# A change to a kernel

A Trainium2 kernel in raw Bass. Each change is traced through the code before it is run; then its result is given, and at the end why.

## The inputs

From the reference program:

~~~python
D_MODEL = 1024
BATCH = 1
SEQ = 1024
DEPTH = 1
DEC_BATCH = 8
DEC_SEQ = 4
PAST_LEN = 4096
PAGE_SIZE = 128
MIX_WIDTH = D_MODEL
N_ATT_HEADS = 4
ATT_HEAD_DIM = MIX_WIDTH // (4 * N_ATT_HEADS)
ATT_V_DIM = 2 * ATT_HEAD_DIM
ATT_WIDTH = N_ATT_HEADS * ATT_V_DIM
QK_WIDTH = N_ATT_HEADS * 2 * ATT_HEAD_DIM
CONV_WIDTH = MIX_WIDTH - ATT_WIDTH
CONV_K = 3
PROJ_WIDTH = 2 * QK_WIDTH + ATT_WIDTH + 3 * CONV_WIDTH
NUM_BUCKETS = 32
MAX_DISTANCE = 128
PEER_HEADS = 8
PEER_N_KEYS = 128
PEER_N_EXPERTS = PEER_N_KEYS * PEER_N_KEYS
PEER_TOPK = 16
PEER_KEY_DIM = 256
PEER_HALF = PEER_KEY_DIM // 2
PEER_BLOCK = 128
QUERY_BLOCK = 128
LN_EPS = 1e-5
DEEPNORM_ALPHA = (2.0 * DEPTH) ** 0.25
DEEPNORM_BETA = (8.0 * DEPTH) ** -0.25
kernel_name = "hybrid_diffattn_shortconv_peer_decode_step"
~~~

The reference program's inputs, by name, type and shape:

~~~text
x_prompt: float32 [1, 1024, 1024]
x_sample: float32 [8, 4, 1024]
cache_k: float32 [1, 320, 128, 4, 2, 64]
cache_v: float32 [1, 320, 128, 4, 128]
state_conv: float32 [1, 8, 2, 512]
page_table: int32 [8, 32]
c_prompt: float32 [1, 1024]
c_sample: float32 [8, 1024]
rel_bias: float32 [32, 4]
w_ada: float32 [1, 1024, 6144]
b_ada: float32 [1, 6144]
w_in: float32 [1, 1024, 3072]
lambda_q1: float32 [1, 64]
lambda_k1: float32 [1, 64]
lambda_q2: float32 [1, 64]
lambda_k2: float32 [1, 64]
subln_w: float32 [1, 128]
conv_w: float32 [1, 3, 512]
w_out: float32 [1, 1024, 1024]
ln1_g: float32 [1, 1024]
ln1_b: float32 [1, 1024]
w_pq: float32 [1, 1024, 2048]
sub_keys: float32 [1, 8, 2, 128, 128]
peer_u: float32 [1, 16384, 1024]
peer_v: float32 [1, 16384, 1024]
ln2_g: float32 [1, 1024]
ln2_b: float32 [1, 1024]
~~~

## The kernel

This version passes the check below. Parts that the changes do not touch are left out, as marked.

~~~python
import math
from contextlib import ExitStack
import numpy as np
import concourse.bass as bass
from concourse import mybir
F32 = mybir.dt.float32
U32 = mybir.dt.uint32
I32 = mybir.dt.int32
ALU = mybir.AluOpType
ACT = mybir.ActivationFunctionType
AX = mybir.AxisListType.X
ds = bass.ds
P = 128
D = 1024
KD = D // P
SEQ = 1024
TILES = SEQ // P
NB, NT = 8, 4
NS = NB * NT
NC = 1 + NB
H, DH, DV = 4, 64, 128
AW = H * DV
PAGES = 32
POOL = 320
# ... lines 25 to 34 left out
BANK = 512
# ... lines 36 to 41 left out
def take(eng, sem, n=1):
    eng.wait_ge(sem, n)
    eng.sem_inc(sem, -n)
class Steps:
    def __init__(self, eng, sem):
        self.eng, self.sem, self.n = eng, sem, 0
# ... lines 48 to 50 left out
    def done(self):
        self.eng.wait_ge(self.sem, self.n)
    def reset(self):
        if self.n:
            self.done()
            self.eng.sem_inc(self.sem, -self.n)
            self.n = 0
    def tell(self, *sems):
        self.done()
        for s in sems:
            self.eng.sem_inc(s, 1)
def flat(ap):
    return ap.rearrange("p a n -> p (a n)")
def over(ap, n):
    return ap.unsqueeze(2).to_broadcast([ap.shape[0], ap.shape[1], n])
def build(nc, A):
    with ExitStack() as top:
# ... lines 68 to 75 left out
        def sbuf(stack, name, shape, dt=F32):
            return stack.enter_context(nc.sbuf_tensor("sb_" + name, shape, dt))
        psum = top.enter_context(nc.psum_tensor("psum", [P, 8, BANK], F32))
# ... lines 79 to 82 left out
        ident = sbuf(top, "ident", [P, P])
# ... lines 84 to 89 left out
        with ExitStack() as mid:
# ... lines 91 to 93 left out
            o_att = sbuf(mid, "o_att", [P, TILES + 1, AW])
            o_convT = sbuf(mid, "o_convT", [P, H, SEQ + NS])
# ... lines 96 to 108 left out
def condition(nc, A, sem, sbuf, psum, mod_dram, ident, sel, ones, modT, lam, eps, **_):
    NBLK, SL = 12, 3
    with ExitStack() as st:
# ... lines 112 to 126 left out
        with nc.Block() as block:
            @block.sync
            def _(sp):
                sp.dma_start(c[0:1, :], A["c_prompt"]).then_inc(consts, 16)
                sp.dma_start(c[1:NC, :], A["c_sample"]).then_inc(consts, 16)
                sp.dma_start(ident[:], A["const_ident"]).then_inc(consts, 16)
# ... lines 133 to 135 left out
                with sp.Fori(0, NBLK // SL) as i:
                    for u in range(SL):
                        take(sp, w_free[u])
                        sp.dma_start(w[:, u], w_v[:, :, ds((i * SL + u) * BANK, BANK)]).then_inc(w_land[u], 16)
                        sp.dma_start(b[:, u, :], A["b_ada"][:, ds((i * SL + u) * BANK, BANK)]).then_inc(w_land[u], 16)
# ... lines 141 to 144 left out
            def _(act):
# ... lines 146 to 148 left out
                nc.scalar.copy(cT[:], psum[:, 2, 0:KD * NC].rearrange("p (k c) -> p k c", k=KD)).then_inc(cT_sbuf, 1)
                with act.Fori(0, NBLK // 6) as i:
                    for n in range(6):
                        take(act, m_psum[n % 2])
                        act.sem_inc(w_free[n % SL], 1)
                        nc.scalar.copy(mod[:, ds((i * 6 + n) * BANK, BANK)], psum[0:NC, n % 2, :]).then_inc(m_free[n % 2], 1)
# ... lines 155 to 212 left out
def project(nc, A, sem, sbuf, psum, ident, modT, qT, kT, v, o_convT, **_):
    with ExitStack() as outer, ExitStack() as st:
# ... lines 215 to 233 left out
        def tiles(eng, body):
            with eng.Fori(0, TILES // 2) as i:
                for u in range(2):
                    body(u, i * 2 + u)
            body(0, None)
        with nc.Block() as block:
            @block.sync
            def _(sp):
                sp.dma_start(w[:, :, 0:2 * AW], w_v[:, :, 0:2 * AW]).then_inc(S["w_land"], 16)
                sp.dma_start(w[:, :, 2 * AW:3 * AW], w_v[:, :, 2 * AW:3 * AW]).then_inc(S["w_land"], 16)
                def body(u, t):
                    take(sp, D2["x_free"][u])
                    if t is None:
                        sp.dma_start(x[0:NS, u, :], xs).then_inc(D2["x_land"][u], 16)
                    else:
                        sp.dma_start(x[:, u, :], flat(x_t[:, ds(t, 1), :])).then_inc(D2["x_land"][u], 16)
# ... lines 250 to 255 left out
                def body(u, t):
                    n = NS if t is None else P
                    take(pe, D2["x_land"][u], 16)
                    take(pe, D2["xT_free"][0])
                    for k in range(KD):
                        ins = nc.tensor.transpose(psum[:, k // 4, (k % 4) * P:(k % 4) * P + n],
                                                  x[0:n, u, k * P:(k + 1) * P], ident[0:n, 0:n])
                    ins.then_inc(D2["xT_ready"][0], 1)
                    take(pe, D2["hT_ready"][u])
                    for j in range(3):
                        take(pe, D2["proj_free"][0])
                        for k in range(KD):
                            ins = nc.tensor.matmul(psum[0:n, 2 + j, :], hTt[:, u, k, 0:n], w[:, k, j * AW:(j + 1) * AW],
                                                   start=(k == 0), stop=(k == KD - 1))
                        ins.then_inc(D2["proj_ready"][0], 1)
                    take(pe, D2["qk_ready"][u])
                    take(pe, D2["qkT_free"][0])
                    for j in range(2 * H):
                        ins = nc.tensor.transpose(psum[:, 5 + j // 4, (j % 4) * P:(j % 4) * P + n],
                                                  qk[0:n, u, j * P:(j + 1) * P], ident[0:n, 0:n])
                    ins.then_inc(D2["qkT_psum"][0], 1)
                tiles(pe, body)
            @block.scalar
            def _(act):
# ... lines 280 to 282 left out
                def body(u, t):
                    n = NS if t is None else P
                    at = SEQ if t is None else t * P
                    for j in range(3):
                        take(act, D2["proj_ready"][0])
                        if j == 0:
                            take(act, D2["stored"][u], 32)
                        if j < 2:
                            step(nc.scalar.copy(qk[0:n, u, j * AW:(j + 1) * AW], psum[0:n, 2 + j, :]))
                        else:
                            step(nc.scalar.copy(vo[0:n, u, :], psum[0:n, 2 + j, :]))
                        step.tell(D2["proj_free"][0])
                        if j == 1:
                            act.sem_inc(D2["qk_ready"][u], 1)
                    if t is None:
                        act.dma_start(ks_out, qk[0:NS, u, AW:2 * AW]).then_inc(D2["stored"][u], 16)
                        act.dma_start(vs_out, vo[0:NS, u, :]).then_inc(D2["stored"][u], 16)
                        step(nc.scalar.copy(v[0:NS, TILES, :], vo[0:NS, u, :]))
                    else:
                        act.dma_start(flat(k_out[:, ds(t, 1), :]), qk[:, u, AW:2 * AW]).then_inc(D2["stored"][u], 16)
                        act.dma_start(flat(v_out[:, ds(t, 1), :]), vo[:, u, :]).then_inc(D2["stored"][u], 16)
                        step(nc.scalar.copy(flat(v[:, ds(t, 1), :]), vo[:, u, :]))
                    take(act, D2["qkT_psum"][0])
                    src = psum[:, 5:7, :].rearrange("p b (h n) -> p b h n", h=H)
                    step(nc.scalar.mul(qT[:, :, ds(at, n)], src[:, 0, :, 0:n], DH ** -0.5))
                    step(nc.scalar.copy(kT[:, :, ds(at, n)], src[:, 1, :, 0:n]))
                    step.tell(D2["qkT_free"][0])
                    step.reset()
# ... lines 311 to 319 left out
                def body(u, t):
                    take(dve, D2["xT_ready"][0])
                    if t is not None:
                        for k in range(KD):
                            src = psum[:, k // 4, (k % 4) * P:(k % 4 + 1) * P]
                            step(nc.vector.tensor_scalar(hTt[:, u, k, :], src, modT[:, 1, k, 0:1], modT[:, 0, k, 0:1],
                                                         ALU.mult, ALU.add))
                        step.tell(D2["hT_ready"][u], D2["xT_free"][0], D2["x_free"][u])
                        step(nc.vector.tensor_copy(hT[:, :, ds(t * P, P)], hTt[:, u]))
                    else:
                        for k in range(KD):
                            src = psum[:, k // 4, (k % 4) * P:(k % 4) * P + NS].rearrange("p (b t) -> p b t", t=NT)
                            dst = hTt[:, u, k, 0:NS].rearrange("p (b t) -> p b t", t=NT)
                            step(nc.vector.tensor_tensor(dst, src, over(modT[:, 1, k, 1:NC], NT), ALU.mult))
                        step.done()
                        for k in range(KD):
                            dst = hTt[:, u, k, 0:NS].rearrange("p (b t) -> p b t", t=NT)
                            step(nc.vector.tensor_tensor(dst, dst, over(modT[:, 0, k, 1:NC], NT), ALU.add))
                        step.tell(D2["hT_ready"][u], D2["xT_free"][0])
                        step(nc.vector.tensor_copy(hT[:, :, SEQ:SEQ + NS], hTt[:, u, :, 0:NS]))
                    step.reset()
                tiles(dve, body)
        st.close()
        conv(nc, A, sem, sbuf, psum, hT, o_convT)
def conv(nc, A, sem, sbuf, psum, hT, o_convT):
    with ExitStack() as st:
# ... lines 346 to 364 left out
        with nc.Block() as block:
            @block.sync
            def _(sp):
# ... lines 368 to 373 left out
                with sp.Fori(0, H) as c:
                    for j in range(3):
                        take(sp, free[j])
                        sp.dma_start(w[:, j], w_v[:, :, ds(c * P + COL[j], P)]).then_inc(land[j], 16)
# ... lines 378 to 400 left out
            def _(act):
                with act.Fori(0, H) as c:
                    for part, (at, n) in enumerate(PARTS):
# ... lines 404 to 408 left out
                        nc.scalar.copy(gc[:, at:at + n], where(part, 0)).then_inc(gc_ready, 1)
            @block.vector
            def _(dve):
# ... lines 412 to 417 left out
                with dve.Fori(0, H) as c:
# ... lines 419 to 444 left out
                    step(nc.vector.tensor_copy(zslast[:, ds(c, 1)].rearrange("p a b r -> p (a b) r"), zs[:, :, NT:NT + 2]))
                    step.reset()
                dve.sem_inc(last_ready, 1)
def prompt_attention(nc, A, sem, sbuf, psum, toep_dram, ident, ones, lam, qT, kT, v, o_att, **_):
    with ExitStack() as st:
# ... lines 450 to 452 left out
        bias = sbuf(st, "bias_now", [P, H, SEQ])
        e = sbuf(st, "scores", [P, 2, 2, SEQ])
        wgt = sbuf(st, "weights", [P, SEQ])
        wT = sbuf(st, "weightsT", [P, TILES, P])
        mx, nmx = sbuf(st, "row_max", [P, 2, 2]), sbuf(st, "neg_max", [P, 2, 2])
        z, rz = sbuf(st, "row_sum", [P, 2, 2]), sbuf(st, "row_scale", [P, 2])
        names = ("staged_pe staged_dve stage_free s_ready s_free e_ready p_ready w_ready w_free wT_psum wT_free wT_ready "
                 "o_ready o_free").split()
        T = {n: sem("at_" + n) for n in names}
        dve_c, act_c, pool_c = sem("at_dve"), sem("at_act"), sem("at_pool")
        def tiles(eng, body):
            for nb in (1, 2):
                with eng.Fori(0, TILES // 2) as i:
                    body(i + (nb - 1) * (TILES // 2), nb)
        with nc.Block() as block:
            @block.gpsimd
            def _(pool):
                step = Steps(pool, pool_c)
                def body(t, nb):
                    take(pool, T["stage_free"])
                    step(nc.gpsimd.tensor_copy(q_now[:], qT[:, :, ds(t * P, P)]))
                    step(nc.gpsimd.tensor_copy(bias[:, :, 0:nb * BANK], strip[:, :, ds(SEQ - t * P, nb * BANK)]))
                    step.tell(T["staged_pe"], T["staged_dve"])
                    step.reset()
                tiles(pool, body)
            @block.tensor
            def _(pe):
# ... lines 480 to 482 left out
                pe.sem_inc(T["o_free"], 1)
                def scores(h, nb):
                    take(pe, T["s_free"])
                    for m in range(2):
                        for b in range(nb):
                            ins = nc.tensor.matmul(psum[:, 2 * m + b, :], q_now[m * DH:(m + 1) * DH, h, :],
                                                   kT[m * DH:(m + 1) * DH, h, b * BANK:(b + 1) * BANK], start=True, stop=True)
                    ins.then_inc(T["s_ready"], 1)
                def values(h, nb):
                    take(pe, T["w_ready"])
                    take(pe, T["wT_free"])
                    for j in range(4 * nb):
                        ins = nc.tensor.transpose(psum[:, 4 + j // 4, (j % 4) * P:(j % 4 + 1) * P],
                                                  wgt[:, j * P:(j + 1) * P], ident[:])
                    ins.then_inc(T["wT_psum"], 1)
                    take(pe, T["wT_ready"])
                    if h == 0:
                        take(pe, T["o_free"])
                    for j in range(4 * nb):
                        ins = nc.tensor.matmul(psum[:, 6, h * DV:(h + 1) * DV], wT[:, j, :], v[:, j, h * DV:(h + 1) * DV],
# ... lines 503 to 505 left out
                def body(t, nb):
                    take(pe, T["staged_pe"])
                    scores(0, nb)
                    for h in range(H):
                        if h + 1 < H:
                            scores(h + 1, nb)
                        values(h, nb)
                tiles(pe, body)
            @block.vector
            def _(dve):
                step = Steps(dve, dve_c)
                dve.sem_inc(T["stage_free"], 1)
                def biased(h, nb):
                    take(dve, T["s_ready"])
                    u = h % 2
                    for m in range(2):
                        step(nc.vector.tensor_tensor_reduce(
                            e[:, u, m, 0:nb * BANK], flat(psum[:, 2 * m:2 * m + nb, :]), bias[:, h, 0:nb * BANK], 1.0, MASKED,
                            ALU.add, ALU.max, mx[:, u, m:m + 1]))
                    step.done()
                    step(nc.vector.tensor_scalar(nmx[:, u, :], mx[:, u, :], -1.0, None, ALU.mult))
# ... lines 527 to 529 left out
                def combined(h, nb):
# ... lines 531 to 534 left out
                    step(nc.vector.tensor_tensor(rz[:, 1:2], rz[:, 1:2], lam[:, 1:2], ALU.mult))
                    step.done()
                    step(nc.vector.tensor_scalar(e[:, u, 1, 0:nb * BANK], e[:, u, 1, 0:nb * BANK], rz[:, 1:2], None, ALU.mult))
                    step.done()
                    take(dve, T["w_free"])
                    step(nc.vector.scalar_tensor_tensor(out=wgt[:, 0:nb * BANK], in0=e[:, u, 0, 0:nb * BANK], scalar=rz[:, 0:1],
                                                        in1=e[:, u, 1, 0:nb * BANK], op0=ALU.mult, op1=ALU.add))
                    step.tell(T["w_ready"])
                def body(t, nb):
                    take(dve, T["staged_dve"])
                    biased(0, nb)
                    for h in range(H):
                        if h + 1 < H:
                            biased(h + 1, nb)
                        combined(h, nb)
                    step.reset()
                tiles(dve, body)
            @block.scalar
            def _(act):
                step = Steps(act, act_c)
                def exps(h, nb):
                    take(act, T["e_ready"])
                    u = h % 2
                    for m in range(2):
                        step(nc.scalar.activation(e[:, u, m, 0:nb * BANK], e[:, u, m, 0:nb * BANK], ACT.Exp,
                                                  bias=nmx[:, u, m:m + 1], accum_out=z[:, u, m:m + 1]))
                    step.tell(T["p_ready"])
                def turned(h, nb):
                    take(act, T["wT_psum"])
                    act.sem_inc(T["w_free"], 1)
                    step(nc.scalar.copy(wT[:, 0:4 * nb, :].rearrange("p j n -> p (j n)"), flat(psum[:, 4:4 + nb, :])))
                    step.tell(T["wT_ready"], T["wT_free"])
                def body(t, nb):
                    exps(0, nb)
                    for h in range(H):
                        if h + 1 < H:
                            exps(h + 1, nb)
                        turned(h, nb)
                    take(act, T["o_ready"])
                    step(nc.scalar.copy(flat(o_att[:, ds(t, 1), :]), psum[:, 6, :]))
                    step.tell(T["o_free"])
                    step.reset()
                tiles(act, body)
def toeplitz(nc, A, sem, sbuf, psum, toep_dram, strip):
    with ExitStack() as st:
# ... lines 580 to 585 left out
        cuts = [(a, min(BANK, TOEP - a)) for a in range(0, TOEP, BANK)]
        with nc.Block() as block:
# ... lines 588 to 600 left out
            def _(pe):
                pe.wait_ge(wide, 1)
                pe.wait_ge(land, 32)
                for h in range(H):
                    if h >= 2:
                        pe.wait_ge(ev, h - 1)
                    for n, (a, w) in enumerate(cuts):
# ... lines 608 to 618 left out
            def _(act):
                for h in range(H):
                    act.wait_ge(ps, h + 1)
                    f = psum[:, 4 * (h % 2):4 * (h % 2) + 4, :].rearrange("p b n -> p (b n)")[:, 0:TOEP]
                    nc.scalar.copy(rows[:, h, :], f).then_inc(ev, 1)
def sample_attention(nc, A, sem, sbuf, psum, ident, lam, qT, kT, v, o_att, **_):
    R = H * 2 * NT
    CH = 4
    NCH = PAGES // CH
    WROW = 2 + AW + NB * R
    with ExitStack() as st:
        pt = sbuf(st, "page_table", [1, NB * PAGES], I32)
        kp = sbuf(st, "k_pages", [P, 2, CH, AW])
        vp = sbuf(st, "v_pages", [P, 2, CH, AW])
        kpT = sbuf(st, "k_pagesT", [P, 2, H, CH * P])
# ... lines 634 to 642 left out
        vb = sbuf(st, "v_new", [NT, NB, AW])
        vb_now = sbuf(st, "v_new_now", [NT, AW])
        sc = sbuf(st, "scores_s", [R, PAST + NT])
        pT = sbuf(st, "probsT", [P, PAGES + 1, R])
# ... lines 647 to 650 left out
        om = sbuf(st, "o_masked", [R, AW])
        zero = sbuf(st, "zeros_s", [R, NS + AW])
        T = {n: sem("sa_" + n) for n in
             ("tab small q_ready bias_psum setup k_free0 k_free1 k_land0 k_land1 v_free0 v_free1 v_land0 v_land1 "
              "kT_act kT_dve kT_done_act kT_done_dve kT_free_act kT_free_dve s_ready s_free s_copied q_now max_ready "
              "exp_ready z_ready pT_psum pT_ready pT_free o_psum om_ready om_free sum_ready").split()}
        dve_c, act_c = sem("sa_dve"), sem("sa_act")
        EXPS, VSLOT = NCH // 2, 3
        def exp_cols(p):
            return slice(p * 2 * BANK, (p + 1) * 2 * BANK + (NT if p == EXPS - 1 else 0))
        def samples(eng, body):
            body(0, None)
            with eng.Fori(0, NB - 1) as i:
                body(i + 1, i)
            body(None, NB - 1)
        with nc.Block() as block:
            @block.sync
            def _(sp):
                sp.dma_start(pt[:], A["page_table"].rearrange("(a b) n -> a (b n)", a=1)).then_inc(T["tab"], 16)
                sp.dma_start(rel[0:BUCKETS, :], A["rel_bias"]).then_inc(T["small"], 16)
                sp.dma_start(hot[:], A["const_tail"]).then_inc(T["small"], 16)
                sp.dma_start(rows[:], A["const_rows"]).then_inc(T["small"], 16)
                for b in range(NB):
                    sp.dma_start(vb[:, b, :], v[b * NT:(b + 1) * NT, TILES, :]).then_inc(T["small"], 16)
                sp.wait_ge(T["tab"], 16)
                cache_k = A["cache_k"][0].rearrange("g p h m d -> g p (h m d)")
                cache_v = A["cache_v"][0].rearrange("g p h d -> g p (h d)")
# ... lines 678 to 687 stand in the diff
                            load(cache_k, kp, "k", b, c)
                        if prev is not None and c >= NCH // 2:
                            for j in range(2):
                                load(cache_v, vp, "v", prev, 2 * (c - NCH // 2) + j)
                samples(sp, body)
            @block.tensor
            def _(pe):
# ... lines 695 to 709 left out
                def turn_keys(c):
                    u = c % 2
                    take(pe, T[f"k_land{u}"], 16 * CH)
                    for h in range(H):
                        who = "act" if h % 2 else "dve"
                        take(pe, T[f"kT_free_{who}"])
                        for g in range(CH):
                            ins = nc.tensor.transpose(psum[:, h, g * P:(g + 1) * P], kp[:, u, g, h * P:(h + 1) * P], ident[:])
# ... lines 718 to 726 left out
                def score_new(b):
                    take(pe, T["s_free"])
                    for h in range(H):
                        ins = nc.tensor.matmul(psum[0:R, 4, 0:NT], q_now[:, h, :], kT[:, h, ds(b * NT + SEQ, NT)],
                                               start=(h == 0), stop=(h == H - 1))
                    ins.then_inc(T["s_ready"], 1)
                def turn_probs(g):
# ... lines 734 to 736 left out
                    for j in range(8 if g < EXPS else 1):
# ... lines 738 to 740 left out
                        ins = nc.tensor.transpose(psum[0:n, 5, col:col + R], ex[:, at:at + n], ident[0:R, 0:R])
                    ins.then_inc(T["pT_psum"], 1)
                def values(c):
                    take(pe, T[f"v_land{c % 2}"], 16 * CH)
                    if c % 2 == 0:
                        take(pe, T["pT_ready"])
                    for g in range(CH):
                        ins = nc.tensor.matmul(psum[0:R, 7, :], pT[:, c * CH + g, :], vp[:, c % 2, g, :],
                                               start=(c == 0 and g == 0), stop=False)
                    ins.then_inc(T[f"v_free{c % 2}"], 1)
                def body(b, prev):
                    if b is not None:
                        take(pe, T["q_now"])
                        turn_keys(0)
                    for c in range(NCH):
                        if b is not None:
                            if c + 1 < NCH:
                                turn_keys(c + 1)
                            score(c)
                        if prev is not None:
                            if 1 <= c <= EXPS + 1:
                                turn_probs(c - 1)
                            if VSLOT <= c < VSLOT + NCH // 2:
                                values(2 * (c - VSLOT))
                                values(2 * (c - VSLOT) + 1)
                            if c == VSLOT + NCH // 2 - 1:
                                take(pe, T["pT_ready"])
                                nc.tensor.matmul(psum[0:R, 7, :], pT[0:NT, PAGES, :], vb_now[:],
                                                 start=False, stop=True).then_inc(T["o_psum"], 1)
                    if b is not None:
                        score_new(b)
                    if prev is not None:
                        take(pe, T["om_ready"])
                        nc.tensor.matmul(psum[0:NS, 6, :], comb[:], om[:], start=False, stop=False,
                                         skip_group_check=True).then_inc(T["om_free"], 1)
# ... lines 776 to 780 left out
            def _(act):
                step = Steps(act, act_c)
                act.wait_ge(T["setup"], 1)
                def copy_keys(c):
                    for h in (1, 3):
# ... lines 786 to 788 left out
                        step(nc.scalar.copy(kpT[:, c % 2, h, :], psum[:, h, :]))
                        step.tell(T["kT_done_act"], T["kT_free_act"])
                def body(b, prev):
                    if b is not None:
                        copy_keys(0)
                    for c in range(NCH):
                        if b is not None and c + 1 < NCH:
                            copy_keys(c + 1)
                        if prev is not None and c < EXPS:
                            if c == 0:
                                take(act, T["max_ready"])
                            s = exp_cols(c)
                            step(nc.scalar.activation(ex[:, s], sc[:, s], ACT.Exp, bias=nmx[:], accum_out=z[:, c:c + 1]))
                            step.tell(*([T["exp_ready"]] + ([T["z_ready"]] if c == EXPS - 1 else [])))
                        if b is not None:
                            take(act, T["s_ready"])
                            step(nc.scalar.activation(sc[:, c * BANK:(c + 1) * BANK], psum[0:R, 4, :], ACT.Identity, bias=far[:]))
                            step.tell(T["s_free"], T["s_copied"])
                    if b is not None:
                        take(act, T["s_ready"])
                        step(nc.scalar.activation(sc[:, PAST:PAST + NT], psum[0:R, 4, 0:NT], ACT.Identity, bias=far[:]))
                        step.tell(T["s_free"], T["s_copied"])
                    step.reset()
                samples(act, body)
                act.wait_ge(T["sum_ready"], 1)
                nc.scalar.copy(o_att[0:NS, TILES, :], psum[0:NS, 6, :]).then_inc(act_c, 1)
                act.wait_ge(act_c, 1)
            @block.vector
            def _(dve):
# ... lines 818 to 827 left out
                for h in range(H):
                    for m in range(2):
                        part = slice(m * DH, (m + 1) * DH)
                        r = h * 2 * NT + m * NT
                        step(nc.vector.tensor_copy(q_all[part, :, h, r:r + NT],
                                                   qT[part, h, SEQ:SEQ + NS].rearrange("p (b t) -> p b t", t=NT)))
# ... lines 834 to 838 left out
                step(nc.vector.tensor_scalar(coef[:], rows[:, 1:2], lam[0:R, 1:2], rows[:, 0:1], ALU.mult, ALU.add))
                step.tell(T["setup"], T["setup"])
                step.reset()
                mask, combs = rows[:, 2:2 + AW], rows[:, 2 + AW:].rearrange("p (b n) -> p b n", b=NB)
# ... lines 843 to 847 left out
                def body(b, prev):
                    if b is not None:
                        step(nc.vector.tensor_copy(q_now[:], q_all[:, ds(b, 1)].rearrange("p a h r -> p (a h) r")))
                        step.tell(T["q_now"])
                        copy_keys(0)
                    if prev is not None:
                        step(nc.vector.tensor_copy(vb_now[:], vb[:, ds(prev, 1), :].rearrange("p a n -> p (a n)")))
                    for c in range(NCH):
                        if b is not None and c + 1 < NCH:
                            copy_keys(c + 1)
                        if b is not None:
                            take(dve, T["s_copied"])
                            if c < NCH - 1:
                                step(nc.vector.tensor_reduce(mxs[:, c:c + 1], sc[:, c * BANK:(c + 1) * BANK], AX, ALU.max))
                        if prev is not None and 1 <= c <= EXPS + 1:
# ... lines 863 to 867 left out
                            else:
                                step(nc.vector.tensor_copy(pT[0:NT, PAGES, :], psum[0:NT, 5, 0:R]))
                            step.tell(T["pT_ready"], T["pT_free"])
                        if prev is not None and c == EXPS + 1:
                            take(dve, T["z_ready"])
                            step(nc.vector.tensor_reduce(rz[:], z[:], AX, ALU.add))
# ... lines 874 to 876 left out
                            step(nc.vector.tensor_tensor(rz[:], rz[:], coef[:], ALU.mult))
                            step.done()
                            take(dve, T["om_free"])
                            step(nc.vector.tensor_scalar(comb[:], combs[:, ds(prev, 1), :].rearrange("p a n -> p (a n)"),
                                                         rz[:], None, ALU.mult))
                    if prev is not None:
                        take(dve, T["o_psum"])
                        step(nc.vector.tensor_tensor(om[:], psum[0:R, 7, :], mask, ALU.mult))
                        step.tell(T["om_ready"])
                    if b is not None:
                        take(dve, T["s_copied"])
                        step(nc.vector.tensor_tensor(sc[:, PAST - P:], sc[:, PAST - P:], tail[:], ALU.add))
                        step.done()
                        step(nc.vector.tensor_reduce(mxs[:, NCH - 1:NCH], sc[:, (NCH - 1) * BANK:], AX, ALU.max))
# ... lines 891 to 893 left out
                        step(nc.vector.tensor_scalar(nmx[:], mx[:], -1.0, None, ALU.mult))
                        step.tell(T["max_ready"])
                    step.reset()
# ... lines 897 to 899 left out
def bcast_rows(nc, psum, bank, lhsT, row_ap):
    for n in range(2):
        ins = nc.tensor.matmul(psum[:, bank + n, :], lhsT, row_ap[:, n * BANK:(n + 1) * BANK], start=True, stop=True)
    return ins
def mix(nc, A, sem, sbuf, psum, x1_dram, h2_dram, mod_dram, gate2, ident, sel, ones, eps, o_att, o_convT, **_):
    with ExitStack() as st:
        w = sbuf(st, "w_out", [P, KD, D])
        mod = sbuf(st, "mod_rest", [NC, 4 * D])
        gate = sbuf(st, "gate1", [P, 2, D])
        sc2, sh2 = sbuf(st, "scale2", [P, 2, D]), sbuf(st, "shift2", [P, 2, D])
        lnr = sbuf(st, "ln1_rows", [1, 2, D])
        lng = sbuf(st, "ln1", [P, 2, D])
# ... lines 912 to 921 stand in the diff
        h2 = sbuf(st, "h2_out", [P, 2, D])
        bn, ag, sd = sbuf(st, "bn1", [P, 2, 6]), sbuf(st, "ag1", [P, 2]), sbuf(st, "sd1", [P, 1])
# ... lines 924 to 929 stand in the diff
        h2_t = h2_dram[0:SEQ, :].rearrange("(t p) d -> p t d", p=P)
# ... lines 931 to 941 stand in the diff
                sp.dma_start(lnr[:, 0, :], A["ln1_g"]).then_inc(T["small"], 16)
                sp.dma_start(lnr[:, 1, :], A["ln1_b"]).then_inc(T["small"], 16)
                sp.dma_start(subr[:], A["subln_w"]).then_inc(T["small"], 16)
                sp.dma_start(mod[:], mod_dram[:, GATE1 * D:]).then_inc(T["small"], 16)
                sp.dma_start(w[:], A["w_out"][0].rearrange("(k p) n -> p k n", p=P)).then_inc(T["w_land"], 16)
                def body(u, t):
                    take(sp, T[f"x_free{u}"])
                    if t is None:
# ... lines 950 to 973 stand in the diff
                for n, (lhsT, row, _) in enumerate(ROWS):
                    if n >= 2:
                        take(pe, T["rows_free"])
                    bcast_rows(nc, psum, 4 + 2 * (n % 2), lhsT, row).then_inc(T["rows_psum"], 1)
# ... lines 978 to 998 stand in the diff
                for n in range(len(ROWS) + 1):
                    take(act, T["rows_psum"])
                    if n < len(ROWS):
                        step(nc.scalar.copy(ROWS[n][2], flat(psum[:, 4 + 2 * (n % 2):6 + 2 * (n % 2), :])))
                    else:
                        step(nc.scalar.mul(sub[:], psum[:, 4, 0:DV], 1.0 - LAM_INIT))
                    step.tell(T["rows_free"])
                step.tell(T["rows_ready"])
# ... lines 1007 to 1020 stand in the diff
                    take(act, T[f"x1_ready{u}"])
                    if t is None:
                        for g in range(P // NS):
                            rows = slice(SEQ + g * NS, SEQ + (g + 1) * NS)
                            act.dma_start(x1_dram[rows, :], x1[0:NS, u, :]).then_inc(T[f"stored{u}"], 16)
                            act.dma_start(h2_dram[rows, :], h2[0:NS, u, :]).then_inc(T[f"stored{u}"], 16)
                    else:
# ... lines 1028 to 1048 stand in the diff
                    take(dve, T["rt_ready"])
                    step(nc.vector.reciprocal(rt[0:n, :], rt[0:n, :]))
# ... lines 1051 to 1062 stand in the diff
                                                        op0=ALU.mult, op1=ALU.add))
                    step.tell(T[f"x_free{u}"])
                    for c in range(2):
                        step(nc.vector.bn_stats(bn[0:n, c, :], t1[0:n, c * BANK:(c + 1) * BANK]))
                    step.done()
                    step(nc.vector.bn_aggr(ag[0:n, :], bn[0:n].rearrange("p a b -> p (a b)")))
                    step.tell(T["var_ready"])
                    take(dve, T["sd_ready"])
                    step(nc.vector.reciprocal(sd[0:n, :], sd[0:n, :]))
                    step.done()
                    step(nc.vector.tensor_scalar(t1[0:n, :], t1[0:n, :], ag[0:n, 0:1], sd[0:n, :], ALU.subtract, ALU.mult))
                    step.done()
                    step(nc.vector.tensor_tensor(t1[0:n, :], t1[0:n, :], lng[0:n, 0, :], ALU.mult))
                    step.done()
                    take(dve, T[f"stored{u}"], 32)
                    step(nc.vector.tensor_tensor(x1[0:n, u, :], t1[0:n, :], lng[0:n, 1, :], ALU.add))
                    step.done()
                    s = int(t is None)
                    step(nc.vector.tensor_tensor(h2[0:n, u, :], x1[0:n, u, :], sc2[0:n, s, :], ALU.mult))
                    step.done()
# ... lines 1083 to 1089 stand in the diff
    USES = SEL // RING
    with ExitStack() as st:
        w = sbuf(st, "w_pq", [P, KD, HP * P])
        subT = sbuf(st, "sub_keysT", [P, HP, PK])
        ring = sbuf(st, "ring", [P, RING, 2 * D])
        stage = sbuf(st, "index_stage", [P, 4, GROUP], U32)
        e_all = sbuf(st, "experts", [P, TILES + 1, SEL], U32)
        g_all = sbuf(st, "gates", [P, TILES + 1, SEL])
# ... lines 1098 to 1115 left out
        T = {n: sem("pr_" + n) for n in
             ("w_land consts rows_psum rows_free rows_ready sub_psum sub_free setup_pe "
              "hsel_land hsel_free_pe hsel_free_act hsel_now hT_psum hT_ready qp_psum qp_ready qT_psum qT_ready sc_psum sc_ready sc_free "
              "e_ready staged hcur_ready hcur_free dots_ready dots_free diag_ready diag_free f_psum f_free f_ready "
              "gx_ready gx_done g_ready var_ready sd_ready y_ready y_stored xres_land xres_free w_free").split()}
# ... lines 1121 to 1127 left out
        def run(eng, expert, select, finish=lambda t, c: None, tidy=lambda: None):
# ... lines 1129 to 1139 left out
            with eng.Fori(1, TILES - 1) as t:
                beside(t, t - 1, t + 1)
            beside(TILES - 1, TILES - 2, None)
            beside(None, TILES - 1, "none")
# ... lines 1144 to 1146 left out
        def index(t):
            return TILES if t is None else t
        def groups_of(t):
            return GROUPS // COPIES if t is None else GROUPS
        with nc.Block() as block:
            @block.sync
            def _(sp):
# ... lines 1154 to 1159 left out
                def select(t, c):
                    if c == 0:
                        take(sp, T["hsel_free_pe"])
                        take(sp, T["hsel_free_act"])
                        sp.dma_start(h_sel[:], flat(h2_t[:, ds(index(t), 1), :])).then_inc(T["hsel_land"], 16)
                def store(t):
# ... lines 1166 to 1168 left out
                    else:
                        sp.dma_start(flat(y_t[:, ds(t, 1), :]), f[:]).then_inc(T["y_stored"], 16)
                def residual(t):
                    take(sp, T["xres_free"])
                    sp.dma_start(x_res[:], flat(x1_t[:, ds(index(t), 1), :])).then_inc(T["xres_land"], 16)
# ... lines 1174 to 1176 left out
                with sp.Fori(0, TILES - 2) as i:
# ... lines 1178 to 1181 left out
                store(TILES - 2)
                residual(TILES - 1)
                store(TILES - 1)
# ... lines 1185 to 1188 left out
            def _(pool):
                step = Steps(pool, pool_c)
                def expert(t, c):
# ... lines 1192 to 1195 left out
                    for s in range(GROUP):
                        take(pool, slot_free[(c * GROUP + s) % RING])
                        if s == 0:
                            src = e_all[:, ds(index(t), 1), c * GROUP:(c + 1) * GROUP]
                            step(nc.gpsimd.tensor_copy(stage[:, c % 4, :], flat(src)))
# ... lines 1201 to 1205 left out
                run(pool, expert, lambda t, c: None, tidy=step.reset)
            @block.tensor
            def _(pe):
# ... lines 1209 to 1216 left out
                for j in range(HP):
                    ins = nc.tensor.transpose(psum[:, 4 + j // 4, (j % 4) * PK:(j % 4 + 1) * PK], qT[:, j, :], ident[:])
# ... lines 1219 to 1221 left out
                def expert(t, c):
# ... lines 1223 to 1227 left out
                    for s in range(GROUP):
                        take(pe, T["diag_ready"])
                        slot = (c * GROUP + s) % RING
                        for n in range(2):
                            ins = nc.tensor.matmul(psum[:, n, :], diag[:, c % 2, s, :], ring[:, slot, D + n * BANK:D + (n + 1) * BANK],
# ... lines 1233 to 1237 left out
                def select(t, c):
                    if c == 0:
                        take(pe, T["hsel_land"], 16)
                        for k in range(KD):
                            ins = nc.tensor.transpose(psum[:, 2 + k // 4, (k % 4) * P:(k % 4 + 1) * P], h_sel[:, k * P:(k + 1) * P], ident[:])
                        ins.then_inc(T["hT_psum"], 1)
                    elif c <= 8:
# ... lines 1245 to 1247 left out
                        for k in range(4 * half, 4 * half + 4):
                            ins = nc.tensor.matmul(psum[:, 4 + n, :], hT[:, k, :], w[:, k, n * BANK:(n + 1) * BANK],
# ... lines 1250 to 1252 left out
                    elif c in (9, 10):
# ... lines 1254 to 1258 left out
                        for j in range(8):
                            hp = (c - 9) * 8 + j
                            ins = nc.tensor.transpose(psum[:, 2 + j // 4, (j % 4) * P:(j % 4 + 1) * P], sc[:, hp, :], ident[:])
# ... lines 1262 to 1270 left out
            def _(act):
                step = Steps(act, act_c)
                act.wait_ge(T["rows_psum"], 1)
                step(nc.scalar.copy(lng[:, 0], flat(psum[:, 0:2, :])))
                step(nc.scalar.copy(lng[:, 1], flat(psum[:, 2:4, :])))
                step(nc.scalar.copy(subT[:].rearrange("p j n -> p (j n)"), flat(psum[:, 4:8, :])))
                step.tell(T["rows_ready"], T["hsel_free_act"])
                step.reset()
                def expert(t, c):
# ... lines 1280 to 1282 left out
                    if c == 0:
                        take(act, T["hcur_free"])
                        take(act, T["g_ready"])
                        step(nc.scalar.copy(h_cur[:], h_sel[:]))
# ... lines 1287 to 1291 left out
                    for s in range(GROUP):
                        k = c * GROUP + s
                        step(nc.scalar.activation(wgt[:, u, s:s + 1], act_g[:, u, s:s + 1], ACT.Copy,
                                                  scale=g_all[:, ds(index(t), 1), k:k + 1].rearrange("p a b -> p (a b)")))
                    step.done()
                    take(act, T["diag_free"])
                    for s in range(GROUP):
                        nc.scalar.activation(diag[:, u, s, :], (fold if t is None else ident)[:], ACT.Copy,
                                             scale=wgt[:, u, s:s + 1]).then_inc(T["diag_ready"], 1)
                    if c == last:
# ... lines 1302 to 1304 left out
                        step(nc.scalar.copy(f[:], flat(psum[:, 0:2, :])))
                        step.tell(T["f_ready"], T["f_free"])
                def select(t, c):
                    if c == 0:
                        take(act, T["hT_psum"])
                        act.sem_inc(T["hsel_free_pe"], 1)
                        step(nc.scalar.copy(hT[:].rearrange("p k n -> p (k n)"), flat(psum[:, 2:4, :])))
                        step.tell(T["hT_ready"])
                    elif c in (2, 4, 6, 8):
# ... lines 1314 to 1317 left out
                        step(nc.scalar.copy(sc[:, 4 * n:4 * n + 4, :].rearrange("p j n -> p (j n)"), psum[:, 4 + n, :]))
# ... lines 1319 to 1506 left out
    for name, shape in _OUTS.items():
# ... lines 1508 to 1511 left out
~~~

## The check

Each version is built for the chip and then run in the instruction-level simulator with its race detector on. The run must end, and the outputs must be finite and agree with the reference within bounds. A version can fail by a data race, a semaphore race, a deadlock, NaN or inf, wrong values, a read of memory that it has not written, or a refusal by the build. The simulator fills memory that was never written with NaN and refuses most reads of bytes that still belong to an earlier tile.

## Change 1, to the kernel above

~~~diff
--- before.py
+++ after.py
@@ -678,10 +678,11 @@
                 def load(cache, slots, x, b, c):
                     u = c % 2
                     take(sp, T[f"{x}_free{u}"])
-                    with sp.Fori(0, CH) as g:
-                        page = sp.value_load(pt[0:1, ds(g + (b * PAGES + c * CH), 1)], min_val=0, max_val=POOL - 1)
-                        sp.dma_start(slots[:, u, ds(g, 1), :].rearrange("p a n -> p (a n)"),
-                                     cache[ds(page, 1)].rearrange("a p n -> (a p) n")).then_inc(T[f"{x}_land{u}"], 16)
+                    pages = [sp.value_load(pt[0:1, ds(b * PAGES + (c * CH + g), 1)], min_val=0, max_val=POOL - 1)
+                             for g in range(CH)]
+                    for g, page in enumerate(pages):
+                        sp.dma_start(slots[:, u, g, :], cache[ds(page, 1)].rearrange("a p n -> (a p) n"))\
+                            .then_inc(T[f"{x}_land{u}"], 16)
                 def body(b, prev):
                     for c in range(NCH):
                         if b is not None:
@@ -912,10 +913,10 @@
         subr = sbuf(st, "subln_row", [1, DV])
         sub = sbuf(st, "subln", [P, DV])
         x = sbuf(st, "x_res", [P, 2, D])
-        o_now = sbuf(st, "o_now", [P, AW])
-        c_now = sbuf(st, "oc_now", [P, H, P])
+        o_now = sbuf(st, "o_now", [P, 2, AW])
+        c_now = sbuf(st, "oc_now", [P, 2, H, P])
         sq = sbuf(st, "o_sq", [P, AW])
-        oT = sbuf(st, "oT", [P, H, P])
+        oT = sbuf(st, "oT", [P, 2, H, P])
         ss, rt = sbuf(st, "ss", [P, H]), sbuf(st, "rt", [P, H])
         t1 = sbuf(st, "t1", [P, D])
         x1 = sbuf(st, "x1_out", [P, 2, D])
@@ -924,6 +925,7 @@
         T = {n: sem("mx_" + n) for n in
              ("w_land small rows_psum rows_free staged o_free x_land0 x_land1 x_free0 x_free1 ss_ready rt_ready on_ready "
               "oT_psum oT_ready mix_psum mix_free var_ready sd_ready rows_ready x1_ready0 x1_ready1 stored0 stored1").split()}
+        TURN = (0, 5)
         dve_c, act_c, pool_c = sem("mx_dve"), sem("mx_act"), sem("mx_pool")
         x_t = A["x_prompt"][0].rearrange("(t p) d -> p t d", p=P)
         x1_t = x1_dram[0:SEQ, :].rearrange("(t p) d -> p t d", p=P)
@@ -931,11 +933,18 @@
         ROWS = [(sel[:, s], mod[:, (kind - GATE1) * D:(kind - GATE1 + 1) * D], dst[:, s])
                 for kind, dst in ((GATE1, gate), (SCALE2, sc2), (SHIFT2, sh2), (GATE2, gate2)) for s in range(2)]
         ROWS += [(ones[0:1, :], lnr[:, j, :], lng[:, j]) for j in range(2)]
-        def tiles(eng, body):
-            with eng.Fori(0, TILES // 2) as i:
+        def tiles(eng, ahead, rest):
+            ahead(0, 0)
+            with eng.Fori(0, TILES // 2 - 1) as i:
                 for u in range(2):
-                    body(u, i * 2 + u)
-            body(0, None)
+                    ahead(1 - u, i * 2 + (u + 1))
+                    rest(u, i * 2 + u)
+            for t in (TILES - 2, TILES - 1):
+                ahead(1 - t % 2, t + 1 if t + 1 < TILES else None)
+                rest(t % 2, t)
+            rest(0, None)
+        def nothing(u, t):
+            pass
         with nc.Block() as block:
             @block.sync
             def _(sp):
@@ -950,24 +959,24 @@
                         sp.dma_start(x[0:NS, u, :], A["x_sample"].rearrange("b t d -> (b t) d")).then_inc(T[f"x_land{u}"], 16)
                     else:
                         sp.dma_start(x[:, u, :], flat(x_t[:, ds(t, 1), :])).then_inc(T[f"x_land{u}"], 16)
-                tiles(sp, body)
+                tiles(sp, nothing, body)
             @block.gpsimd
             def _(pool):
                 step = Steps(pool, pool_c)
                 def body(u, t):
                     take(pool, T["o_free"])
                     if t is None:
-                        step(nc.gpsimd.tensor_copy(o_now[0:NS, :], o_att[0:NS, TILES, :]))
-                        step(nc.gpsimd.tensor_copy(c_now[:, :, 0:NS], o_convT[:, :, SEQ:SEQ + NS]))
+                        step(nc.gpsimd.tensor_copy(o_now[0:NS, u, :], o_att[0:NS, TILES, :]))
+                        step(nc.gpsimd.tensor_copy(c_now[:, u, :, 0:NS], o_convT[:, :, SEQ:SEQ + NS]))
                     else:
-                        step(nc.gpsimd.tensor_copy(o_now[:], flat(o_att[:, ds(t, 1), :])))
-                        step(nc.gpsimd.tensor_copy(c_now[:], o_convT[:, :, ds(t * P, P)]))
+                        step(nc.gpsimd.tensor_copy(o_now[:, u, :], flat(o_att[:, ds(t, 1), :])))
+                        step(nc.gpsimd.tensor_copy(c_now[:, u], o_convT[:, :, ds(t * P, P)]))
                     step.tell(T["staged"])
                     step.reset()
-                tiles(pool, body)
+                tiles(pool, body, nothing)
             @block.tensor
             def _(pe):
-                pe.sem_inc(T["o_free"], 1)
+                pe.sem_inc(T["o_free"], 2)
                 pe.sem_inc(T["x_free0"], 1)
                 pe.sem_inc(T["x_free1"], 1)
                 pe.wait_ge(T["small"], 64)
@@ -978,21 +987,23 @@
                 take(pe, T["rows_free"])
                 nc.tensor.matmul(psum[:, 4, 0:DV], ones[0:1, :], subr[:], start=True, stop=True).then_inc(T["rows_psum"], 1)
                 pe.wait_ge(T["w_land"], 16)
-                def body(u, t):
+                def turn(u, t):
                     n = NS if t is None else P
                     take(pe, T["on_ready"])
                     for h in range(H):
-                        ins = nc.tensor.transpose(psum[:, 0, h * P:h * P + n], sq[0:n, h * P:(h + 1) * P], ident[0:n, 0:n])
+                        ins = nc.tensor.transpose(psum[:, TURN[u], h * P:h * P + n], sq[0:n, h * P:(h + 1) * P], ident[0:n, 0:n])
                     ins.then_inc(T["oT_psum"], 1)
+                def product(u, t):
+                    n = NS if t is None else P
                     take(pe, T["mix_free"])
                     take(pe, T["oT_ready"])
                     for k in range(KD):
-                        lhsT = oT[:, k, 0:n] if k < H else c_now[:, k - H, 0:n]
+                        lhsT = oT[:, u, k, 0:n] if k < H else c_now[:, u, k - H, 0:n]
                         for c in range(2):
-                            ins = nc.tensor.matmul(psum[0:n, 1 + c, :], lhsT, w[:, k, c * BANK:(c + 1) * BANK],
+                            ins = nc.tensor.matmul(psum[0:n, 1 + 2 * u + c, :], lhsT, w[:, k, c * BANK:(c + 1) * BANK],
                                                    start=(k == 0), stop=(k == KD - 1))
                     ins.then_inc(T["mix_psum"], 1)
-                tiles(pe, body)
+                tiles(pe, turn, product)
             @block.scalar
             def _(act):
                 step = Steps(act, act_c)
@@ -1007,14 +1018,16 @@
                 act.sem_inc(T["stored0"], 32)
                 act.sem_inc(T["stored1"], 32)
                 step.reset()
-                def body(u, t):
+                def ahead(u, t):
                     n = NS if t is None else P
                     take(act, T["ss_ready"])
                     step(nc.scalar.activation(rt[0:n, :], ss[0:n, :], ACT.Sqrt, bias=eps[0:n, :], scale=1.0 / DV))
                     step.tell(T["rt_ready"])
                     take(act, T["oT_psum"])
-                    step(nc.scalar.copy(oT[:, :, 0:n], psum[:, 0, :].rearrange("p (h n) -> p h n", h=H)[:, :, 0:n]))
+                    step(nc.scalar.copy(oT[:, u, :, 0:n], psum[:, TURN[u], :].rearrange("p (h n) -> p h n", h=H)[:, :, 0:n]))
                     step.tell(T["oT_ready"])
+                def rest(u, t):
+                    n = NS if t is None else P
                     take(act, T["var_ready"])
                     step(nc.scalar.activation(sd[0:n, :], ag[0:n, 1:2], ACT.Sqrt, bias=eps[0:n, :]))
                     step.tell(T["sd_ready"])
@@ -1028,21 +1041,21 @@
                         act.dma_start(flat(x1_t[:, ds(t, 1), :]), x1[:, u, :]).then_inc(T[f"stored{u}"], 16)
                         act.dma_start(flat(h2_t[:, ds(t, 1), :]), h2[:, u, :]).then_inc(T[f"stored{u}"], 16)
                     step.reset()
-                tiles(act, body)
+                tiles(act, ahead, rest)
                 act.wait_ge(T["stored0"], 32 * (P // NS))
                 act.wait_ge(T["stored1"], 32)
             @block.vector
             def _(dve):
                 step = Steps(dve, dve_c)
-                dve.sem_inc(T["mix_free"], 1)
+                dve.sem_inc(T["mix_free"], 2)
                 dve.wait_ge(T["rows_ready"], 1)
                 step(nc.vector.tensor_scalar(sc2[:], sc2[:], 1.0, None, ALU.add))
                 step.reset()
-                def body(u, t):
+                def ahead(u, t):
                     n = NS if t is None else P
                     take(dve, T["staged"])
                     for h in range(H):
-                        o = o_now[0:n, h * DV:(h + 1) * DV]
+                        o = o_now[0:n, u, h * DV:(h + 1) * DV]
                         step(nc.vector.tensor_tensor_reduce(sq[0:n, h * DV:(h + 1) * DV], o, o, 1.0, 0.0, ALU.mult, ALU.add,
                                                             ss[0:n, h:h + 1]))
                     step.tell(T["ss_ready"])
@@ -1051,12 +1064,14 @@
                     step.done()
                     for h in range(H):
                         s = slice(h * DV, (h + 1) * DV)
-                        step(nc.vector.scalar_tensor_tensor(out=sq[0:n, s], in0=o_now[0:n, s], scalar=rt[0:n, h:h + 1],
+                        step(nc.vector.scalar_tensor_tensor(out=sq[0:n, s], in0=o_now[0:n, u, s], scalar=rt[0:n, h:h + 1],
                                                             in1=sub[0:n, :], op0=ALU.mult, op1=ALU.mult))
                     step.tell(T["on_ready"])
+                def rest(u, t):
+                    n = NS if t is None else P
                     take(dve, T["mix_psum"])
                     dve.sem_inc(T["o_free"], 1)
-                    step(nc.vector.tensor_tensor(t1[0:n, :], flat(psum[0:n, 1:3, :]), gate[0:n, int(t is None), :], ALU.mult))
+                    step(nc.vector.tensor_tensor(t1[0:n, :], flat(psum[0:n, 1 + 2 * u:3 + 2 * u, :]), gate[0:n, int(t is None), :], ALU.mult))
                     step.tell(T["mix_free"])
                     take(dve, T[f"x_land{u}"], 16)
                     step(nc.vector.scalar_tensor_tensor(out=t1[0:n, :], in0=x[0:n, u, :], scalar=ALPHA, in1=t1[0:n, :],
@@ -1083,7 +1098,7 @@
                     step(nc.vector.tensor_tensor(h2[0:n, u, :], h2[0:n, u, :], sh2[0:n, s, :], ALU.add))
                     step.tell(T[f"x1_ready{u}"])
                     step.reset()
-                tiles(dve, body)
+                tiles(dve, ahead, rest)
 def peer(nc, A, sem, sbuf, psum, x1_dram, h2_dram, ident, ones, eps, gate2, **_):
     GROUPS = SEL // GROUP
     COPIES = P // NS
~~~

### Trace

1. The diff in order.
 - `load`: a runtime `Fori` over CH=4 becomes four `value_load`s, then four DMAs. It touches `pt`, `kp`/`vp` and the `k_land`/`v_land` semaphores.
 - `mix` buffers: `o_now`, `c_now` and `oT` get two slots. `sq`, `ss`, `rt`, `t1`, `sd` and `ag` stay single.
 - `TURN = (0, 5)` names the transpose banks. The product moves to banks 1-2 (u=0) and 3-4 (u=1).
 - `tiles` now takes `ahead` and `rest`, with `ahead(0, 0)` before the `Fori` and a trip count of 3.
 - sync uses `rest` only, gpsimd `ahead` only. Tensor, scalar and vector are split in two.
 - `o_free` and `mix_free` start at 2.

2. `load`. Does any page go to a wrong slot? For c=5, g=2 the index is `b*32 + 22` and the slot is `slots[:, 1, 2, :]`, as before. One `take` of the free semaphore covers four DMAs, each adding 16, and the reader takes `16 * CH` = 64, so only the full count passes. `pt` is loaded once behind `wait_ge(T["tab"], 16)`. Four register values are now live together; no printed line gives a register limit. No fault shows.

3. Tile order. `ahead(0,0)`; then for i=0: ahead(1,1), rest(0,0), ahead(0,2), rest(1,1); i=1 covers ahead 3 and 4 with rest 2 and 3; i=2 covers ahead 5 and 6 with rest 4 and 5. The tail is ahead(1,7), rest(0,6), ahead(0,None), rest(1,7), rest(0,None). Each tile appears once per half and slot parity agrees.

4. `o_free` and the staged slots. Pool takes 1 for tile 0 and 1 for tile 1 from the initial 2. Tile 2 reuses slot 0 and needs `dve.sem_inc(T["o_free"], 1)` in rest(0), after `take(dve, T["mix_psum"])`. By then product(0) has read `c_now` slot 0, and ahead(0) on Vector has finished with `o_now` slot 0. The slots close. Pool's `body` ends in `step.reset()`, so its counter is balanced.

5. PSUM. Can setup banks 4-7 still be in use when bank 5 or 4 is written? turn(0) needs `on_ready`, Vector starts after `rows_ready`, and ScalarE tells that after its last row copy. Turn(2) rewrites bank 0 only after product(0) took `oT_ready`, which follows ScalarE's copy. Product(2) rewrites banks 1-2 after a third `mix_free`, sent when Vector's read in rest(0) is done. At most the pair 1-2 is read while 3-4 is written. The banks are separated.

6. `oT` slot 0 is rewritten in ScalarE ahead(2) after `oT_psum` for tile 2. TensorE issues those transposes after product(0), and the Trainium skill's TensorE page has matmuls start and complete in program order. That reuse is ordered.

7. `sq`, still single. Vector in `ahead` first writes it by `tensor_tensor_reduce(sq[0:n, h * DV:(h + 1) * DV], o, o, ...)`, then rewrites it normalised and does `step.tell(T["on_ready"])`. TensorE reads it in `turn` after `take(pe, T["on_ready"])`. The old body next ran `take(dve, T["mix_psum"])`, which put the following tile's write behind the transposes. Does anything replace that wait?
 - Tile 2: Vector's ahead(2) follows rest(0), which took mix_psum of product(0). TensorE ran turn(0), turn(1), product(0), so turn(1) has finished. Ordered.
 - Tile 5, a middle trip: ahead(5) follows rest(3), hence product(3), hence turn(4). Ordered. The last, ahead(None), follows rest(6), after turn(7). Ordered.
 - Tile 1: Vector runs ahead(0) and then ahead(1), with no rest between. After telling `on_ready` for tile 0 its next lines are `take(dve, T["staged"])` and the write to `sq`. `staged` for tile 1 comes from Pool, whose second `o_free` unit was given at the start. Nothing in that chain depends on turn(0).
 So Vector's write of tile 1's squares into `sq[0:128, 0:128]` and onward meets TensorE's four transposes reading `sq` for tile 0. Both are released by the same `on_ready` point. No semaphore runs from those transposes to that write: `oT_psum` is taken by ScalarE alone, and `rt_ready` is taken only after the four square writes. The accesses are unordered on every schedule.

8. `ss` and `rt`. Vector's ahead(1) writes `ss` after `rt_ready` of tile 0, so ScalarE's read is done. ScalarE rewrites `rt` after `ss_ready` of tile 1, which Vector tells after tile 0's products. These close.

9. The step counters across the runtime loop. `ahead` holds no `step.reset()`; `rest` ends with one. Vector's ahead(0) takes 4 + 1 + 4 = 9 steps, so the loop is entered with n=9 (after the setup `reset`), and the first traced wait inside is for 13. At the end of the body n and the semaphore are 0. Does trip 2 meet the same value? Four reductions bring the semaphore to 4, while the emitted `wait_ge` still asks 13. ScalarE likewise enters with 2 and would wait for 3 while holding 1. The body of `Steps.__call__` is left out, but `done` waits on `self.n` and `reset` clears it, so the constant is fixed at build time. The second trip cannot proceed.

10. Which comes first? The `sq` conflict falls in the first trip, between tiles 0 and 1, with Vector writing right behind the `on_ready` signal. The stuck counter is met only when the loop starts its second trip, at ahead for tile 3. Both are certain from the printed lines, and the race is earlier. The forecast is a data race on `sq` between VectorE's tile 1 write and TensorE's tile 0 transposes, with a deadlock behind it had the run continued.

Verdict before the run: it fails with a data race (chance of passing: 3 in 100).

### Result

The version failed with a data race.

~~~text
RaceCondition: Single-core race (core 0)
WRITE(sb_o_sq) without proper synchronization with prior op READ(sb_o_sq) which is PE instruction #3152, but this WRITE is only synchronized with PE instructions through #3151.
Prior Instruction I-6080 :  PE Matmult out=[dt.float32@psum_set:[[4096, 128], [1, 128]]] in=[dt.float32@sb_ident_set:[[128, 128], [1, 128]], dt.float32@sb_o_sq_set:[[512, 128], [1, 128]]] start_tensor_calc=True stop_tensor_calc=True is_transpose=True tile_size=(128, 128) tile_position=(0, 0) 
Current Instruction I-6442 : DVE TENSOR_TENSOR_REDUCE out=[dt.float32@sb_o_sq_set:[[512, 128], [1, 128]], dt.float32@sb_ss_set:[[4, 128], [1, 1]]] in=[dt.float32@sb_o_now_set+512:[[1024, 128], [1, 128]], dt.float32@sb_o_now_set+512:[[1024, 128], [1, 128]], 0, 1] isa_opcode=174 verify=True op_name=TENSOR_TENSOR_REDUCE rd1_en=True subdim=0 shape=CustomDveShape.TTSS imm2=0.0 row=1 perf_max=0 stateful=False 
~~~

## Trying a fix

Step 7 found this: the message's DVE TENSOR_TENSOR_REDUCE WRITE of sb_o_sq, reading sb_o_now+512 (slot 1, tile 1), is ordered only through PE #3151, before transpose #3152. Two `sq` slots supply separation. Step 9's carried step counts on Vector and ScalarE are mended by resets ending `ahead`.

~~~diff
--- before.py
+++ after.py
@@ -916,5 +916,5 @@
         o_now = sbuf(st, "o_now", [P, 2, AW])
         c_now = sbuf(st, "oc_now", [P, 2, H, P])
-        sq = sbuf(st, "o_sq", [P, AW])
+        sq = sbuf(st, "o_sq", [P, 2, AW])
         oT = sbuf(st, "oT", [P, 2, H, P])
         ss, rt = sbuf(st, "ss", [P, H]), sbuf(st, "rt", [P, H])
@@ -992,5 +992,5 @@
                     take(pe, T["on_ready"])
                     for h in range(H):
-                        ins = nc.tensor.transpose(psum[:, TURN[u], h * P:h * P + n], sq[0:n, h * P:(h + 1) * P], ident[0:n, 0:n])
+                        ins = nc.tensor.transpose(psum[:, TURN[u], h * P:h * P + n], sq[0:n, u, h * P:(h + 1) * P], ident[0:n, 0:n])
                     ins.then_inc(T["oT_psum"], 1)
                 def product(u, t):
@@ -1027,4 +1027,5 @@
                     step(nc.scalar.copy(oT[:, u, :, 0:n], psum[:, TURN[u], :].rearrange("p (h n) -> p h n", h=H)[:, :, 0:n]))
                     step.tell(T["oT_ready"])
+                    step.reset()
                 def rest(u, t):
                     n = NS if t is None else P
@@ -1057,5 +1058,5 @@
                     for h in range(H):
                         o = o_now[0:n, u, h * DV:(h + 1) * DV]
-                        step(nc.vector.tensor_tensor_reduce(sq[0:n, h * DV:(h + 1) * DV], o, o, 1.0, 0.0, ALU.mult, ALU.add,
+                        step(nc.vector.tensor_tensor_reduce(sq[0:n, u, h * DV:(h + 1) * DV], o, o, 1.0, 0.0, ALU.mult, ALU.add,
                                                             ss[0:n, h:h + 1]))
                     step.tell(T["ss_ready"])
@@ -1065,7 +1066,8 @@
                     for h in range(H):
                         s = slice(h * DV, (h + 1) * DV)
-                        step(nc.vector.scalar_tensor_tensor(out=sq[0:n, s], in0=o_now[0:n, u, s], scalar=rt[0:n, h:h + 1],
+                        step(nc.vector.scalar_tensor_tensor(out=sq[0:n, u, s], in0=o_now[0:n, u, s], scalar=rt[0:n, h:h + 1],
                                                             in1=sub[0:n, :], op0=ALU.mult, op1=ALU.mult))
                     step.tell(T["on_ready"])
+                    step.reset()
                 def rest(u, t):
                     n = NS if t is None else P
~~~

Tile 1 writes slot 1 while tile 0's transposes read slot 0. Tile 2 reuses slot 0 after `mix_psum` of product(0), hence after turn(0). Both halves now begin each trip with a step count of zero, so build-time waits match. The second slot costs 2 KiB per partition, which likely fits. The remaining risk is a fault in the overlapped tail, where `mix_psum` can run one ahead, or one hidden behind the first race. Chance of passing: 88 in 100.

The patched version passed the check.

The pass shows that the version with the `sq` slots and the two resets together neither races nor deadlocks; neither of these two parts was run alone, and the patched version was not run on a chip. It cures the fault: the pair no longer shares bytes, and both step counters enter every trip at zero. No overlap of the change is given up, since `tell` had already waited for all the steps that `reset` waits for. The price is the second slot's space.

## Why change 1 failed

The rule comes from the code: `sq` had one slot, and Vector may rewrite a slot only after TensorE's transposes have read it. Before the change, `take(dve, T["mix_psum"])` stood between one tile's use of `sq` and the next tile's write, and TensorE issues the product that raises it after the transposes.

The second rule, for the step counters: the build fixes each wait's constant from one tracing of the loop body, so the count on entering a runtime loop has to equal the count at the end of a trip.

A chip is exposed to the race too: the Trainium skill's architecture page ("The Big Picture") calls unsynchronised concurrent access to the same memory a real hazard.

The trace in hindsight. The trace's forecast was right. Step 7 decided it, and named the pair in the message.

Step 5 is false in "At most the pair 1-2 is read while 3-4 is written". In the tail TensorE goes from product(7) to product(None) with no `turn` between them, and the ninth unit of `mix_free` comes from rest(6), so product(None) can write banks 1-2 while rest(7) reads banks 3-4. Before that, product(t+1) follows turn(t+2), whose `on_ready` Vector tells only after rest(t), so no product is written during a read. The banks still differ, so its conclusion holds.

Step 7 is also wrong to call tile 5's trip a middle one: by step 3 ahead(5) is in the last of the three trips, i=2. The ordering it gives for tile 5 holds.

Step 9 rests on the left-out body of `Steps.__call__`, but its counts hold on recount. Step 10 therefore says too much when it calls both faults certain from the printed lines: that holds for the race, while the deadlock is inferred. That deadlock was never seen in a run, because the race came first. The patched version ends both `ahead` bodies with `step.reset()`, so its pass does not show the deadlock either; it shows only that the loop ends once the counters are balanced.

To carry over. When a tile loop is split so that one half runs a tile ahead, check for each buffer left with a single slot whether the wait that ordered its next write stayed in the half that now runs later, above all between the prologue and the first trip. Check also that a step counter enters the runtime loop at the value it has at the end of a trip.
